# A change to a kernel

A Trainium2 kernel in Tile. Each change is traced through the code before it is run; then its result is given, and at the end why.

## The inputs

From the reference program:

~~~python
D_MODEL = 2048
BATCH = 1
SEQ = 512
DEPTH = 1
CHUNK = 64
EPS = 1e-6
MIX_WIDTH = D_MODEL
SSD_HEAD_DIM = 64
SSD_INNER = MIX_WIDTH // 2
SSD_HEADS = SSD_INNER // SSD_HEAD_DIM
SSD_GROUPS = 2
SSD_STATE = 128
SSD_CONV = 4
SSD_CONV_DIM = SSD_INNER + 2 * SSD_GROUPS * SSD_STATE
FOX_HEAD_DIM = 64
FOX_INNER = MIX_WIDTH - SSD_INNER
FOX_HEADS = FOX_INNER // FOX_HEAD_DIM
Q_BLOCK = 128
PEER_HEADS = 8
PEER_N_KEYS = 128
PEER_N_EXPERTS = PEER_N_KEYS * PEER_N_KEYS
PEER_KEY_DIM = 256
PEER_TOPK = 16
PEER_TOKEN_BLOCK = 128
IN_SPLITS = (SSD_INNER, SSD_CONV_DIM, SSD_HEADS, FOX_INNER, FOX_INNER, FOX_INNER, FOX_HEADS)
IN_PROJ_DIM = sum(IN_SPLITS)
kernel_name = "hymba_ssd_fox_peer_block"
_drawn_inputs = setup_inputs
def setup_inputs(seed: int = 0) -> dict:
    key = jax.random.key(seed)
    ks = jax.random.split(key, 20)
    f32 = jnp.float32
    nrm = lambda k, shape: jax.random.normal(k, shape, f32)
    dt0 = jnp.exp(jax.random.uniform(ks[5], (SSD_HEADS,), f32, np.log(1e-3), np.log(1e-1)))
    return {
        "x": nrm(ks[0], (BATCH, SEQ, D_MODEL)),
        "ln1_w": 1.0 + 0.02 * nrm(ks[1], (D_MODEL,)),
        "w_in": nrm(ks[2], (D_MODEL, IN_PROJ_DIM)) * D_MODEL ** -0.5,
        "conv_w": nrm(ks[3], (SSD_CONV, SSD_CONV_DIM)) * SSD_CONV ** -0.5,
        "conv_b": 0.02 * nrm(ks[4], (SSD_CONV_DIM,)),
        "dt_bias": dt0 + jnp.log(-jnp.expm1(-dt0)),
        "a_log": jnp.log(jax.random.uniform(ks[6], (SSD_HEADS,), f32, 1.0, 16.0)),
        "d_skip": 1.0 + 0.1 * nrm(ks[7], (SSD_HEADS,)),
        "ssd_norm_w": 1.0 + 0.02 * nrm(ks[8], (SSD_INNER,)),
        "fox_f_bias": jnp.linspace(1.0, 6.0, FOX_HEADS, dtype=f32) + 0.1 * nrm(ks[9], (FOX_HEADS,)),
        "w_out": nrm(ks[10], (MIX_WIDTH, D_MODEL)) * MIX_WIDTH ** -0.5,
        "ln2_w": 1.0 + 0.02 * nrm(ks[11], (D_MODEL,)),
        "peer_wq": nrm(ks[12], (D_MODEL, PEER_HEADS * PEER_KEY_DIM)) * D_MODEL ** -0.5,
        "peer_k1": nrm(ks[13], (PEER_HEADS, PEER_N_KEYS, PEER_KEY_DIM // 2)) * (PEER_KEY_DIM // 2) ** -0.5,
        "peer_k2": nrm(ks[14], (PEER_HEADS, PEER_N_KEYS, PEER_KEY_DIM // 2)) * (PEER_KEY_DIM // 2) ** -0.5,
        "peer_u": nrm(ks[15], (PEER_N_EXPERTS, D_MODEL)) * D_MODEL ** -0.5,
        "peer_v": nrm(ks[16], (PEER_N_EXPERTS, D_MODEL)) * PEER_HEADS ** -0.5,
        "lnf_w": 1.0 + 0.02 * nrm(ks[17], (D_MODEL,)),
    }
def setup_inputs(seed=0):
    import zlib
    import numpy as np
    out = dict(_drawn_inputs(seed))
    spreads = {}
    factors = {'ssd_norm_w': 8.366, 'lnf_w': 22.492, 'ln2_w': 14.494}
    for name, (base, spread) in spreads.items():
        noise = np.random.default_rng([zlib.crc32(name.encode()), seed]).standard_normal(out[name].shape)
        drawn = base * np.exp(spread * noise) if base else spread * noise
        out[name] = __import__('jax').numpy.asarray(drawn.astype(out[name].dtype))
    for name, factor in factors.items():
        out[name] = (out[name] * factor).astype(out[name].dtype)
    return out
~~~

## The kernel

This version passes the check below. Parts that the changes do not touch are left out, as marked.

~~~python
from contextlib import ExitStack
import numpy as np
import concourse.bass as bass
import concourse.tile as tile
from concourse import mybir
from concourse.masks import make_identity
F32 = mybir.dt.float32
F32R = mybir.dt.float32r
BF16 = mybir.dt.bfloat16
U32 = mybir.dt.uint32
AF = mybir.ActivationFunctionType
OP = mybir.AluOpType
AX = mybir.AxisListType
PSUM = bass.MemoryType.PSUM
DRAM = bass.MemoryType.DRAM
P = 128
T = 512
NT = 4
D = 2048
KC = 16
EPS = 1e-6
H = 16
HD = 64
PH = 8
TOPK = 16
NE = 16384
DT = 3
DN = DT * P
GB = 4
TG = 32
NTG = DN // TG
NEG = -3.0e38
LATE = 11
G_FIRST = 0.6
G_LAST = 0.6
LAG = 1
SIDE0 = -20.0
SIDE = 1.6
CAND = [16, 8, 5, 4, 3, 2, 2, 2] + [1] * 8
COFF = [int(s) for s in np.cumsum([0] + CAND)]
NCAND = COFF[-1]
B_DTF, B_SSD, B_QK, NWT = 0, 1, 13, 29
def bcast(ap, offset, dims):
    return bass.AP(tensor=ap.tensor, offset=ap.offset + offset, ap=[[0, P]] + dims)
class K:
    def __init__(self, tc, io, out, stop=None, dbg=None):
        self.tc, self.nc, self.io, self.out = tc, tc.nc, io, out
        self.stop, self.dbg = stop, dbg or {}
    def pool(self, es, name, bufs=1, space=None, **kw):
        if space is not None:
            kw["space"] = space
        if space is not DRAM:
            kw["reuse_waits"] = "tile"
        return es.enter_context(self.tc.tile_pool(name=name, bufs=bufs, **kw))
    def wload(self, src, shape, eng):
        nc = self.nc
        br, bh, bl = self.w_bufs
        raw = self.wp.tile(shape, F32, name="w_raw", tag="w_raw", bufs=br)
        nc.sync.dma_start(raw, src)
        hi = self.wp.tile(shape, F32R, name="w_hi", tag="w_hi", bufs=bh)
        lo = self.wp.tile(shape, F32R, name="w_lo", tag="w_lo", bufs=bl)
        nc.scalar.activation(hi, raw, AF.Copy)
        sub = eng.tensor_sub(lo, raw, hi.bitcast(F32))
        if eng is nc.gpsimd:
            self.pace = sub.ins
        else:
            self.pace_v = sub.ins
        return hi, lo
    def wpieces(self, src, n, piece, engines=None):
        nk, w = piece
        for i, k0 in enumerate(range(0, n, nk)):
            eng = engines[i % len(engines)] if engines else self.nc.vector
            hi, lo = self.wload(src[:, k0:k0 + nk, :], [P, nk, w], eng)
            for k in range(nk):
                yield k0 + k, hi[:, k, :], lo[:, k, :]
    def project_t(self, src, Th, Tl, ps=None):
        nc = self.nc
        if ps is None:
            ps = self.pp.tile([P, T], F32, name="mm", tag="mm", bufs=4)
        for kc, wh, wl in self.wpieces(src, KC, (8, P)):
            nc.tensor.matmul(ps, wh, Th[:, kc, :], start=(kc == 0), stop=False)
            nc.tensor.matmul(ps, wh, Tl[:, kc, :], start=False, stop=False)
            nc.tensor.matmul(ps, wl, Th[:, kc, :], start=False, stop=(kc == KC - 1))
        return ps
    def project_n(self, src, Th, Tl):
        nc = self.nc
        ps = [self.pp.tile([P, 512], F32, name="mm", tag="mm", bufs=4) for _ in range(NT)]
        for kc, wh, wl in self.wpieces(src, KC, (2, 512)):
            for t in range(NT):
                s = slice(t * P, (t + 1) * P)
                nc.tensor.matmul(ps[t], Th[:, kc, s], wh, start=(kc == 0), stop=False)
                nc.tensor.matmul(ps[t], Th[:, kc, s], wl, start=False, stop=False)
                nc.tensor.matmul(ps[t], Tl[:, kc, s], wh, start=False, stop=(kc == KC - 1))
        return ps
    def rstd(self, pool, ss, n, w, tag):
        nc = self.nc
        v = pool.tile([P, w], F32, name="rs_v", tag=tag + "v", bufs=2)
        r = pool.tile([P, w], F32, name="rs_r", tag=tag + "r", bufs=2)
        q = pool.tile([P, w], F32, name="rs_q", tag=tag + "q", bufs=2)
        nc.vector.tensor_scalar(v, ss, 1.0 / n, EPS, op0=OP.mult, op1=OP.add)
        nc.gpsimd.tensor_tensor(r, v, self.mhalf[:, :w], op=OP.pow)
        nc.vector.tensor_mul(q, r, r)
        nc.vector.tensor_mul(q, q, v)
        nc.vector.tensor_scalar(q, q, -0.5, 1.5, op0=OP.mult, op1=OP.add)
        nc.vector.tensor_mul(r, r, q)
        return r
    def to_T(self, src, t, Th, Tl, k0=0, n=KC):
        nc = self.nc
        for b in range(0, n, 4):
            tp = self.pp.tile([P, 4, P], F32, name="tp", tag="tp", bufs=2)
            for j in range(4):
                nc.tensor.transpose(tp[:, j, :], src[:, (b + j) * P:(b + j + 1) * P], self.ident)
            hs = Th[:, k0 + b:k0 + b + 4, t * P:(t + 1) * P]
            nc.scalar.activation(hs, tp, AF.Copy)
            nc.vector.tensor_sub(Tl[:, k0 + b:k0 + b + 4, t * P:(t + 1) * P], tp, hs.bitcast(F32))
    def lnrow(self, w):
        r = self.bp.tile([P, D], F32, name="lnrow", tag="lnrow", bufs=1)
        self.nc.sync.dma_start(r, bcast(w, 0, [[1, D]]))
        return r
    def new_T(self):
        return (self.tpool.tile([P, KC, T], F32R, name="T_hi", tag="T_hi", bufs=1),
                self.tpool.tile([P, KC, T], F32R, name="T_lo", tag="T_lo", bufs=1))
    def build(self):
        tc, nc = self.tc, self.nc
        with ExitStack() as es:
# ... lines 126 to 129 left out
            with ExitStack() as es_mid:
                with ExitStack() as es2:
# ... lines 132 to 134 left out
                    with ExitStack() as es3:
                        self.bp = self.pool(es3, "big")
                        self.front()
                        if self.stop == "front":
                            return
                        self.mid_split()
                    self.mid_out(es_mid)
                self.t2 = self.pool(es, "t2")
                self.sx = self.pool(es, "sx")
                self.mid_norm()
            self.wp = self.pool(es, "wpool2")
# ... lines 146 to 152 left out
    def dump(self, name, tile_ap):
        if name in self.dbg:
            self.nc.sync.dma_start(self.dbg[name], tile_ap)
    def consts(self):
        nc, io, cp = self.nc, self.io, self.cp
        self.ident = cp.tile([P, P], F32, name="ident")
        make_identity(nc, self.ident)
        self.identb = cp.tile([P, P], BF16, name="identb")
        nc.vector.tensor_copy(self.identb, self.ident)
        self.maskb = cp.tile([P, P], BF16, name="maskb")
# ... lines 163 to 165 left out
        self.maskT = cp.tile([P, P], F32, name="maskT")
# ... lines 167 to 169 left out
        self.iota = cp.tile([P, P], F32, name="iota")
        nc.gpsimd.iota(self.iota, pattern=[[1, P]], base=0, channel_multiplier=0,
                       allow_small_or_imprecise_dtypes=True)
        self.mhalf = cp.tile([P, 4], F32, name="mhalf")
        nc.vector.memset(self.mhalf, -0.5)
        self.convw = cp.tile([P, 12, 4], F32, name="convw")
        nc.scalar.dma_start(self.convw, io["conv_w"])
        self.convb = cp.tile([P, 12], F32, name="convb")
        nc.scalar.dma_start(self.convb, io["conv_b"])
        self.bias = cp.tile([64, 1], F32, name="bias")
# ... lines 180 to 182 left out
        self.sgn = cp.tile([64, 1], F32, name="sgn")
        nc.vector.memset(self.sgn[0:32, :], 1.0)
        nc.vector.memset(self.sgn[32:64, :], -1.0)
        self.alog = cp.tile([16, 1], F32, name="alog")
        nc.scalar.dma_start(self.alog, io["a_log"])
        self.dskip = cp.tile([P, H], F32, name="dskip")
        nc.scalar.dma_start(self.dskip, bcast(io["d_skip"], 0, [[1, H]]))
    def front(self):
        tc, nc, io = self.tc, self.nc, self.io
        Th, Tl = self.new_T()
        self.mixn = self.bp.tile([P, NT, 1024], F32, name="mixn", tag="mixn")
        self.mixf = self.bp.tile([P, 8, T], F32, name="mixf", tag="mixf")
        ln1 = self.lnrow(io["ln1_w"])
        with ExitStack() as es:
            xp = self.pool(es, "xp")
            for t in range(NT):
                xt = xp.tile([P, D], F32, name="xt", tag="xt", bufs=2)
                nc.sync.dma_start(xt, io["x"][t])
                jk = xp.tile([P, D], BF16, name="jk", tag="jk", bufs=2)
                ss = xp.tile([P, 1], F32, name="ss", tag="ss", bufs=2)
                nc.scalar.activation(jk, xt, AF.Square, accum_out=ss)
                r = self.rstd(xp, ss, D, 1, "n1")
                nc.vector.scalar_tensor_tensor(xt, xt, r, ln1, op0=OP.mult, op1=OP.mult)
                self.to_T(xt, t, Th, Tl)
            self.dtf(Th, Tl, xp)
        with ExitStack() as es:
            sp = self.pool(es, "ssd")
            for g in range(2):
                self.ssd(g, Th, Tl, sp)
        self.fox_v(Th, Tl)
        with ExitStack() as es:
            fp = self.pool(es, "fox")
            for hp in range(8):
                self.fox(hp, Th, Tl, fp)
        self.dump("mixn", self.mixn)
        self.dump("mixf", self.mixf)
    def dtf(self, Th, Tl, xp):
        nc, io, cp = self.nc, self.io, self.cp
        ps = self.project_t(io["wT"][B_DTF], Th, Tl)
        N = 64
        new = lambda n: xp.tile([N, T], F32, name=n, tag=n)
        v, e, s, s2, p = new("dv"), new("de"), new("dsx"), new("ds2"), new("dp")
        nc.vector.tensor_scalar(v, ps[:N, :], self.bias, self.sgn, op0=OP.add, op1=OP.mult)
        nc.vector.scalar_tensor_tensor(e, v, -1.0, v, op0=OP.mult, op1=OP.max)
        nc.scalar.activation(e, e, AF.Exp, scale=-1.0)
        nc.vector.tensor_scalar(s, e, 2.0, None, op0=OP.add)
        nc.vector.reciprocal(s, s)
        nc.vector.tensor_mul(s, s, e)
        nc.vector.tensor_mul(s2, s, s)
        nc.vector.tensor_scalar(p, s2, 1.0 / 19, None, op0=OP.mult)
        for c in (17, 15, 13, 11, 9, 7, 5, 3):
            nc.vector.scalar_tensor_tensor(p, p, 1.0 / c, s2, op0=OP.add, op1=OP.mult)
        nc.vector.scalar_tensor_tensor(p, p, 1.0, s, op0=OP.add, op1=OP.mult)
        nc.vector.tensor_scalar(p, p, 2.0, None, op0=OP.mult)
        sp = xp.tile([N, T], F32, name="softp")
        nc.vector.scalar_tensor_tensor(sp, v, 0.0, p, op0=OP.max, op1=OP.add)
        ab = xp.tile([N, T], F32, name="ab")
        nc.vector.memset(ab, 0.0)
        A = xp.tile([16, 1], F32, name="Aneg")
        nc.scalar.activation(A, self.alog, AF.Exp)
        nc.vector.tensor_scalar(e[0:16, :], sp[0:16, :], A, -1.0, op0=OP.mult, op1=OP.mult)
        ones = xp.tile([N, T], F32, name="ones", tag="ones")
        nc.vector.memset(ones, 1.0)
        for c in range(NT):
            s_ = slice(c * P, (c + 1) * P)
            nc.vector.tensor_tensor_scan(ab[0:16, s_], ones[0:16, s_], e[0:16, s_], 0.0,
                                         op0=OP.mult, op1=OP.add)
        nc.vector.tensor_tensor_scan(ab[32:48, :], ones[32:48, :], sp[32:48, :], 0.0,
                                     op0=OP.mult, op1=OP.subtract)
        self.rows = self.dp.tile([N, T], F32, name="rows")
        nc.scalar.dma_start(self.rows, ab)
        self.nab = cp.tile([P, NT, N], F32, name="nab")
        self.nsp = cp.tile([P, NT, N], F32, name="nsp")
        for src, dst in ((ab, self.nab), (sp, self.nsp)):
            tp = self.pp.tile([P, NT, N], F32, name="tp", tag="tp", bufs=2)
            for c in range(NT):
                nc.tensor.transpose(tp[:, c, :], src[:, c * P:(c + 1) * P], self.ident[:N, :N])
            nc.vector.tensor_copy(dst, tp)
        self.eac = cp.tile([P, NT, H], F32, name="eac")
        nc.scalar.activation(self.eac, self.nab[:, :, 0:16], AF.Exp)
        self.dump("ab", ab)
        self.dump("sp", sp)
    def conv(self, blk, ps, pool, tag):
        nc = self.nc
        acc = pool.tile([P, T], F32, name="cv_" + tag, tag="cv_" + tag, bufs=2 if tag == "x" else 1)
        w = lambda k: self.convw[:, blk, k:k + 1]
        nc.vector.tensor_scalar(acc, ps, w(3), self.convb[:, blk:blk + 1], op0=OP.mult, op1=OP.add)
        for k in range(3):
            n = 3 - k
            nc.vector.scalar_tensor_tensor(acc[:, n:], ps[:, :T - n], w(k), acc[:, n:],
                                           op0=OP.mult, op1=OP.add)
        nc.scalar.activation(acc, acc, AF.Silu)
        return acc
    def ssd(self, g, Th, Tl, sp):
        nc, io = self.nc, self.io
        wT = io["wT"]
        b0 = B_SSD + 6 * g
        R = 8
        CT = self.conv(10 + g, self.project_t(wT[b0 + 1], Th, Tl), sp, "C")
        BT = self.conv(8 + g, self.project_t(wT[b0], Th, Tl), sp, "B")
        Bn = sp.tile([P, NT, P], F32, name="Bn", tag="Bn")
        tp = self.pp.tile([P, NT, P], F32, name="tp", tag="tp", bufs=2)
# ... lines 285 to 287 left out
        xs = sp.tile([P, NT, 512], F32, name="xs", tag="xs")
        for j in range(4):
            xT = self.conv(4 * g + j, self.project_t(wT[b0 + 2 + j], Th, Tl), sp, "x")
            tp = self.pp.tile([P, NT, P], F32, name="tp", tag="tp", bufs=2)
# ... lines 292 to 298 left out
        nw = sp.tile([P, 512], F32, name="nw", tag="nw")
        nc.sync.dma_start(nw, bcast(io["ssd_norm_w"], g * 512, [[1, 512]]))
        ss = sp.tile([P, NT], F32, name="sss", tag="sss")
# ... lines 302 to 304 left out
        for c in range(NT):
            arow = sp.tile([P, R, P], F32, name="arow", tag="arow", bufs=1)
# ... lines 307 to 309 left out
            cd = sp.tile([P, R], F32, name="cd", tag="cd", bufs=2)
            dc = sp.tile([P, R], F32, name="dc", tag="dc", bufs=2)
# ... lines 312 to 317 left out
            cb = self.pp.tile([P, P], F32, name="at", tag="at", bufs=2)
            cs = slice(c * P, (c + 1) * P)
            nc.tensor.matmul(cb, BT[:, cs], CT[:, cs], start=True, stop=True)
            cbm = sp.tile([P, P], F32, name="cbm", tag="cbm", bufs=2)
            nc.vector.tensor_mul(cbm, cb, self.maskT)
            M = sp.tile([P, R, P], F32, name="M", tag="M", bufs=1)
            nc.vector.tensor_mul(M, arow, cbm[:, None, :].to_broadcast([P, R, P]))
            xdt = sp.tile([P, 512], F32, name="xdt", tag="xdt", bufs=1)
            nc.vector.tensor_mul(hv(xdt), hv(xs[:, c, :]), hb(dtn))
            yd = self.pp.tile([P, 512], F32, name="at", tag="at", bufs=2)
# ... lines 328 to 330 left out
            y = sp.tile([P, 512], F32, name="y", tag="y", bufs=2)
            nc.vector.tensor_mul(hv(y), hv(xs[:, c, :]), hb(self.dskip[:, g * R:(g + 1) * R]))
            nc.vector.tensor_add(y, y, yd)
            if c:
                yo = self.pp.tile([P, 512], F32, name="at", tag="at", bufs=2)
                nc.tensor.matmul(yo, CT[:, cs], prev, start=True, stop=True)
                tmp = sp.tile([P, 512], F32, name="yt", tag="yt", bufs=1)
                nc.vector.tensor_mul(hv(tmp), hv(yo), hb(self.eac[:, c, g * R:(g + 1) * R]))
                nc.vector.tensor_add(y, y, tmp)
            if c < NT - 1:
                nc.vector.tensor_mul(hv(xdt), hv(xdt), hb(dc))
                st = self.pp.tile([P, 512], F32, name="at", tag="at", bufs=2)
                nc.tensor.matmul(st, Bn[:, c, :], xdt, start=True, stop=True)
                new = sp.tile([P, 512], F32, name="prev", tag="prev", bufs=2)
# ... lines 345 to 356 left out
    def fox_v(self, Th, Tl):
        nc = self.nc
        self.vn = self.bp.tile([P, NT, 1024], F32, name="vn", tag="vn")
        for i in range(2):
            ps = self.project_n(self.io["wN"][2 + i], Th, Tl)
            for t in range(NT):
                nc.scalar.activation(self.vn[:, t, i * 512:(i + 1) * 512], ps[t], AF.Copy)
    def fox(self, hp, Th, Tl, fp):
        nc, io = self.nc, self.io
        q = fp.tile([P, T], F32, name="fq", tag="fq", bufs=2)
        k = fp.tile([P, T], F32, name="fk", tag="fk", bufs=2)
        nc.scalar.activation(q, self.project_t(io["wT"][B_QK + 2 * hp], Th, Tl), AF.Copy, scale=HD ** -0.5)
        nc.scalar.activation(k, self.project_t(io["wT"][B_QK + 2 * hp + 1], Th, Tl), AF.Copy)
        yT = self.pp.tile([P, T], F32, name="mm", tag="mm", bufs=4)
        for hh in range(2):
            h = 2 * hp + hh
            rs = slice(hh * HD, (hh + 1) * HD)
            crow = fp.tile([P, T], F32, name="crow", tag="crow", bufs=2)
            nc.sync.dma_start(crow, bcast(self.rows, (32 + h) * T, [[1, T]]))
            pT = fp.tile([P, NT, T], F32, name="pT", tag="pT", bufs=2)
            for t in range(NT):
                qe = (t + 1) * P
                S = self.pp.tile([P, T], F32, name="at", tag="at", bufs=2)
                ts_ = slice(t * P, qe)
                nc.tensor.matmul(S[:, :qe], q[rs, ts_], k[rs, :qe], start=True, stop=False,
                                 skip_group_check=True)
                nc.tensor.matmul(S[:, ts_], self.identb, self.maskb, start=False, stop=True,
                                 skip_group_check=True)
                pr = fp.tile([P, T], F32, name="pr", tag="pr", bufs=3)
                nc.vector.scalar_tensor_tensor(pr[:, :qe], S[:, :qe], self.nab[:, t, 32 + h:33 + h],
                                               crow[:, :qe], op0=OP.add, op1=OP.subtract)
                mx = fp.tile([P, 1], F32, name="mx", tag="mx", bufs=4)
                nc.vector.tensor_reduce(mx, pr[:, :qe], axis=AX.X, op=OP.max, negate=True)
                sm = fp.tile([P, 1], F32, name="sm", tag="sm", bufs=4)
                nc.scalar.activation(pr[:, :qe], pr[:, :qe], AF.Exp, bias=mx, accum_out=sm)
                nc.vector.reciprocal(sm, sm)
                nc.vector.tensor_scalar(pr[:, :qe], pr[:, :qe], sm, None, op0=OP.mult)
                tp = self.pp.tile([P, NT, P], F32, name="tp", tag="tp", bufs=2)
                for c in range(t + 1):
                    nc.tensor.transpose(tp[:, c, :], pr[:, c * P:(c + 1) * P], self.ident)
                nc.scalar.activation(pT[:, :t + 1, ts_], tp[:, :t + 1, :], AF.Copy)
                for c in range(t + 1):
                    nc.tensor.matmul(yT[rs, ts_], self.vn[:, c, h * HD:(h + 1) * HD], pT[:, c, ts_],
                                     start=(c == 0), stop=(c == t), skip_group_check=True)
        nc.vector.tensor_copy(self.mixf[:, hp, :], yT)
    def mid_split(self):
        nc = self.nc
        self.mixT = Th, Tl = self.new_T()
        for t in range(NT):
            self.to_T(self.mixn[:, t, :], t, Th, Tl, 0, 8)
        for c in range(8):
            nc.scalar.activation(Th[:, 8 + c, :], self.mixf[:, c, :], AF.Copy)
            nc.vector.tensor_sub(Tl[:, 8 + c, :], self.mixf[:, c, :], Th[:, 8 + c, :].bitcast(F32))
    def mid_out(self, es):
        nc, io = self.nc, self.io
        mp = self.mp = self.pool(es, "mid", side="right")
        self.ln2 = mp.tile([P, D], F32, name="ln2")
        nc.sync.dma_start(self.ln2, bcast(io["ln2_w"], 0, [[1, D]]))
        self.x1d = [self.dp.tile([P, D], F32, name=f"x1d{t}") for t in range(NT)]
        self.x1 = x1 = [mp.tile([P, D], F32, name=f"x1_{t}") for t in range(NT)]
        self.ss2 = ss = [mp.tile([P, 4], F32, name=f"ss2_{t}") for t in range(NT)]
        for dc in range(4):
            cs = slice(dc * 512, (dc + 1) * 512)
            for t in range(NT):
                nc.sync.dma_start(x1[t][:, cs], io["x"][t][:, cs])
            ps = self.project_n(io["wo"][dc], *self.mixT)
            for t in range(NT):
                nc.vector.tensor_add(x1[t][:, cs], x1[t][:, cs], ps[t])
                nc.scalar.dma_start(self.x1d[t][:, cs], x1[t][:, cs])
                jk = mp.tile([P, 512], BF16, name="jk2", tag="jk2", bufs=2)
                nc.scalar.activation(jk, x1[t][:, cs], AF.Square, accum_out=ss[t][:, dc:dc + 1])
    def mid_norm(self):
        nc, mp, x1 = self.nc, self.mp, self.x1
        self.T2 = [self.t2.tile([P, KC, DN], F32R, name=f"T2{n}") for n in "hl"]
        self.T3 = [self.sx.tile([P, KC, P], F32R, name=f"T3{n}", tag="row", bufs=2) for n in "hl"]
        self.h2n = self.sx.tile([P, D], F32, name="h2n")
        for t in range(NT):
            sm = mp.tile([P, 1], F32, name="sm2", tag="sm2", bufs=2)
            nc.vector.reduce_sum(sm, self.ss2[t], axis=AX.X)
            r = self.rstd(mp, sm, D, 1, "n2")
            o = self.h2n if t == DT else x1[t]
            nc.vector.scalar_tensor_tensor(o, x1[t], r, self.ln2, op0=OP.mult, op1=OP.mult)
            if t < DT:
                self.to_T(o, t, *self.T2)
            else:
                self.to_T(o, 0, *self.T3)
    def scores(self, tk):
        nc, io = self.nc, self.io
        kT = self.sx.tile([P, 16, P], F32, name="kT", tag="S", bufs=4)
        nc.sync.dma_start(kT, io["kT"])
        v = [tk.tile([P, PH, 2, TOPK], F32, name=f"tk_v{t}") for t in range(NT)]
        iu = [tk.tile([P, PH, 2, TOPK], U32, name=f"tk_iu{t}") for t in range(NT)]
        for c4 in range(4):
            qp = [self.pp.tile([P, DN], F32, name="mm", tag="mm", bufs=4) for _ in range(4)]
            q3 = self.pp.tile([P, 512], F32, name="at", tag="at", bufs=2)
            for kc, wh, wl in self.wpieces(io["wq"][c4], KC, (2, 512), (nc.vector, nc.gpsimd)):
                f, l = kc == 0, kc == KC - 1
                for j in range(4):
                    c = slice(j * P, (j + 1) * P)
                    nc.tensor.matmul(qp[j], wh[:, c], self.T2[0][:, kc, :], start=f, stop=False)
                    nc.tensor.matmul(qp[j], wh[:, c], self.T2[1][:, kc, :], start=False, stop=False)
                    nc.tensor.matmul(qp[j], wl[:, c], self.T2[0][:, kc, :], start=False, stop=l)
                nc.tensor.matmul(q3, self.T3[0][:, kc, :], wh, start=f, stop=False)
                nc.tensor.matmul(q3, self.T3[0][:, kc, :], wl, start=False, stop=False)
                nc.tensor.matmul(q3, self.T3[1][:, kc, :], wh, start=False, stop=l)
            qn = tk.tile([P, 512], F32, name="qn", tag="tk_oh", bufs=5)
            nc.scalar.activation(qn, q3, AF.Copy)
            tp = self.pp.tile([P, 4, P], F32, name="tp", tag="tp", bufs=2)
            for j in range(4):
                nc.tensor.transpose(tp[:, j, :], qn[:, j * P:(j + 1) * P], self.ident)
            for j in range(4):
                hh = c4 * 4 + j
                q = tk.tile([P, T], F32, name="pq", tag="tk_oh", bufs=5)
                nc.scalar.activation(q[:, :DN], qp[j], AF.Copy)
                nc.scalar.activation(q[:, DN:], tp[:, j, :], AF.Copy)
                sp = self.pp.tile([P, NT, P], F32, name="at", tag="at", bufs=2)
                for t in range(NT):
                    nc.tensor.matmul(sp[:, t, :], q[:, t * P:(t + 1) * P], kT[:, hh, :], start=True, stop=True)
                S = tk.tile([P, NT, P], F32, name="S", tag="tk_oh", bufs=5)
                nc.scalar.activation(S, sp, AF.Copy)
                for t in (3, 0, 1, 2):
                    self.top16(tk, S[:, t, :], v[t][:, hh // 2, hh % 2, :], iu[t][:, hh // 2, hh % 2, :], "mr1")
        return v, iu
    def top16(self, pool, S, v, i, tag):
        nc = self.nc
        w = S.shape[-1]
        s2 = pool.tile([P, w], F32, name="mr", tag=tag, bufs=2)
        nc.vector.max(out=v[:, 0:8], in_=S)
        nc.vector.max_index(out=i[:, 0:8], in_max=v[:, 0:8], in_values=S)
        nc.vector.match_replace(out=s2, in_to_replace=v[:, 0:8], in_values=S, imm_value=NEG)
        nc.vector.max(out=v[:, 8:16], in_=s2)
        nc.vector.max_index(out=i[:, 8:16], in_max=v[:, 8:16], in_values=s2)
    def topk(self, t, up, v, iu, res):
        nc = self.nc
        new = lambda n, shape, dt=F32, b=1: up.tile(shape, dt, name=n, tag=n, bufs=b)
# ... lines 492 to 496 left out
        for src, dst in ((v, cand), (ix, code)):
# ... lines 498 to 523 left out
        sm = new("tk_sm", [P, PH])
        nc.vector.reduce_sum(sm, g, axis=AX.X)
# ... lines 526 to 533 left out
    def gates(self, t, up, res):
        nc = self.nc
        new = lambda n, shape, dt=F32, b=1: up.tile(shape, dt, name=n, tag=n, bufs=b)
# ... lines 537 to 542 left out
        def turn():
            tp = self.pp.tile([P, 3, P], F32, name="tp", tag="tp", bufs=2)
            for j, src in enumerate((fi[:, 0, :], fi[:, 1, :], res["g"])):
                nc.tensor.transpose(tp[:, j, :], src, self.ident)
            nc.scalar.activation(tr, tp, AF.Copy)
        yield 1.0, turn
        yield None, None
        for p in range(P // TG):
            gb = [self.sx.tile([P, 64, TG], F32, name="gb", tag="S", bufs=4) for _ in range(2)]
            for k4 in range(0, TG, 4):
                A = up.tile([P, 4, P], F32, name="ga_A", tag="tk_oh", bufs=5)
                B = up.tile([P, 4, P], F32, name="ga_B", tag="tk_oh", bufs=5)
# ... lines 555 to 560 left out
                def mm(A=A, B=B, k4=k4, gb=gb, p=p):
                    tag = "at" if k4 % 8 else "tp"
                    ps = self.pp.tile([P, 4, P], F32, name=tag, tag=tag, bufs=2)
                    for k in range(4):
                        nc.tensor.matmul(ps[:, k, :], B[:, k, :], A[:, k, :], start=True, stop=True)
                    for i in range(2):
                        nc.scalar.activation(gb[i][:, :, k4:k4 + 4],
                                             ps[:, :, i * 64:(i + 1) * 64].rearrange("p k n -> p n k"), AF.Copy)
                    if k4 + 4 == TG:
                        for i in range(2):
                            nc.scalar.dma_start(self.Gd[:, t * (P // TG) + p, i * 64:(i + 1) * 64, :], gb[i])
                yield 1.6, mm
    def gather(self):
        nc, io = self.nc, self.io
        act = self.cp.tile([P, P], F32, name="act")
        def rows(src, j):
            row = self.sx.tile([P, D], F32, name="row", tag="row", bufs=2)
            with self.tc.issue_after(self.pace):
                nc.gpsimd.indirect_dma_start(out=row, out_offset=None, in_=src,
                                             in_offset=bass.IndirectOffsetOnAxis(ap=self.idx3[:, j:j + 1], axis=0))
            return row
        def dot(row, j):
            nc.vector.scalar_tensor_tensor(row, row, 1.0, self.h2n, op0=OP.mult, op1=OP.mult,
                                           accum_out=act[:, j:j + 1])
        def add(row, j):
            nc.vector.scalar_tensor_tensor(self.x2[DT], row, act[:, j:j + 1], self.x2[DT],
                                           op0=OP.mult, op1=OP.add)
        for src, use in ((io["u"], dot), (io["v"], add)):
# ... lines 589 to 599 left out
    def peer_init(self):
        self.NG = P // GB
        self.Gd = self.dp.tile([P, NTG, P, TG], F32, name="Gd")
        self.Ad = {}
        self.idx3 = self.cp.tile([P, P], U32, name="idx3")
        self.g3 = self.cp.tile([P, P], F32, name="g3")
        self.ga = None
        self.left = 2 * P
        self.todo = LATE * GB * (G_FIRST + G_LAST) + (self.NG - LATE) * GB * 2
        self.owed = 0.0
    def tick(self, share=1.0):
        self.todo -= share
        if self.ga is None:
            return
        self.owed += share * self.left / max(self.todo - 2, 1)
        while self.owed >= 1 and self.left:
            self.owed -= 1
            self.left -= 1
            next(self.ga, None)
    def up(self, gi, engines, side=None):
        nc = self.nc
        Th, Tl = self.T2
        A = self.sx.tile([P, GB, DN], F32, name="A", tag="A", bufs=2)
        for i in range(GB):
            ps = self.pp.tile([P, DN], F32, name="at", tag="at", bufs=2) if side is None else \
                self.pp.tile([P, DN], F32, name="mm", tag="mm", bufs=4)
# ... lines 626 to 634 left out
    def peer_prologue(self, tk, top):
# ... lines 636 to 657 left out
        m, state, later = main(), {"due": SIDE0, "on": True}, []
        def side():
            for w in later[:]:
                w[0] -= 1
# ... lines 662 to 674 left out
        with self.tc.manual_schedule(engines={nc.tensor.engine}):
            while state["on"]:
                A = self.up(gi, (nc.gpsimd,), side)
                self.Ad[gi] = self.dp.tile([P, GB, DN], F32, name=f"Ad{gi}")
# ... lines 679 to 681 left out
    def down(self, gi, A, fu, share=1.0):
        nc, io = self.nc, self.io
        G = fu.tile([P, NTG, GB, TG], F32, name="G", tag="G", bufs=1)
# ... lines 685 to 687 left out
        Wh = fu.tile([P, GB, DN], F32R, name="Wh", tag="Wh", bufs=2)
        Wl = fu.tile([P, GB, DN], F32R, name="Wl", tag="Wl", bufs=2)
        nc.scalar.activation(Wh, A, AF.Copy)
        nc.vector.tensor_sub(Wl, A, Wh.bitcast(F32))
        rows = io["v"][gi * GB * P:(gi + 1) * GB * P, :].rearrange("(b p) d -> p b d", p=P)
        for dc in range(4):
# ... lines 694 to 696 left out
            for t in range(DT):
                ps = self.pp.tile([P, 512], F32, name="mm", tag="mm", bufs=4)
# ... lines 699 to 706 left out
    def peer(self, es, first):
        nc, io = self.nc, self.io
        fu = self.pool(es, "fu")
        self.x2 = [self.sx.tile([P, D], F32, name="x2", tag="S", bufs=4) for _ in range(NT)]
        for t in range(NT):
            nc.scalar.dma_start(self.x2[t], self.x1d[t])
        before = None
        for gi in range(first, self.NG):
            A = self.up(gi, (nc.vector, nc.gpsimd))
# ... lines 716 to 718 left out
        for gi in range(first):
            A = self.sx.tile([P, GB, DN], F32, name="A", tag="A", bufs=2)
# ... lines 721 to 726 left out
        lnf = self.sx.tile([P, D], F32, name="lnf", tag="row", bufs=2)
        nc.scalar.dma_start(lnf, bcast(io["lnf_w"], 0, [[1, D]]))
        for t in (DT,) + tuple(range(DT)):
            x2 = self.x2[t]
            sm = fu.tile([P, 1], F32, name="sm3", tag="sm3", bufs=2)
            jk = self.sx.tile([P, D], BF16, name="jk3", tag="row", bufs=2)
# ... lines 733 to 736 left out
def build(tc, io, out, stop=None, dbg=None):
    K(tc, io, out, stop, dbg).build()
def layout(a):
# ... lines 740 to 750 left out
    t3 = lambda m: m.reshape(KC, P, -1).transpose(1, 0, 2)
# ... lines 752 to 755 left out
    out["wo"] = np.stack([t3(f["w_out"][:, i * 512:(i + 1) * 512]) for i in range(4)])
# ... lines 757 to 770 left out
def kernel(**inputs):
# ... lines 772 to 774 left out
    arrays, io = {}, {}
    for name, a in layout(inputs).items():
        arrays[f"in_{name}_dram"] = a
        io[name] = nc.dram_tensor(f"in_{name}_dram", a.shape, mybir.dt.from_np(a.dtype),
                                  kind="ExternalInput").ap()
    out = nc.dram_tensor("out_0_dram", (NT, P, D), F32, kind="ExternalOutput").ap()
# ... lines 781 to 785 left out
~~~

## The check

Each version is built for the chip and then run in the instruction-level simulator with its race detector on. The run must end, and the outputs must be finite and agree with the reference within bounds. A version can fail by a data race, a semaphore race, a deadlock, NaN or inf, wrong values, a read of memory that it has not written, or a refusal by the build. The simulator fills memory that was never written with NaN and refuses most reads of bytes that still belong to an earlier tile. Tile gives a tile its slot at its first write; tiles of one tag take their slots in the order in which the code first writes them, while other ready work may be reordered; a deadlock over slots is found when the kernel is built.

## Change 1, to the kernel above

~~~diff
--- before.py
+++ after.py
@@ -73,16 +73,17 @@
             hi, lo = self.wload(src[:, k0:k0 + nk, :], [P, nk, w], eng)
             for k in range(nk):
                 yield k0 + k, hi[:, k, :], lo[:, k, :]
-    def project_t(self, src, Th, Tl, ps=None):
-        nc = self.nc
-        if ps is None:
-            ps = self.pp.tile([P, T], F32, name="mm", tag="mm", bufs=4)
+    def project_t(self, src, Th, Tl, slot=None):
+        nc = self.nc
+        ps = self.pp.tile([P, T], F32, name="mm", tag="mm", bufs=4)
         for kc, wh, wl in self.wpieces(src, KC, (8, P)):
             nc.tensor.matmul(ps, wh, Th[:, kc, :], start=(kc == 0), stop=False)
             nc.tensor.matmul(ps, wh, Tl[:, kc, :], start=False, stop=False)
             nc.tensor.matmul(ps, wl, Th[:, kc, :], start=False, stop=(kc == KC - 1))
+            if slot and kc % 4 == 3:
+                slot()
         return ps
-    def project_n(self, src, Th, Tl):
+    def project_n(self, src, Th, Tl, slot=None):
         nc = self.nc
         ps = [self.pp.tile([P, 512], F32, name="mm", tag="mm", bufs=4) for _ in range(NT)]
         for kc, wh, wl in self.wpieces(src, KC, (2, 512)):
@@ -91,6 +92,8 @@
                 nc.tensor.matmul(ps[t], Th[:, kc, s], wh, start=(kc == 0), stop=False)
                 nc.tensor.matmul(ps[t], Th[:, kc, s], wl, start=False, stop=False)
                 nc.tensor.matmul(ps[t], Tl[:, kc, s], wh, start=False, stop=(kc == KC - 1))
+            if slot:
+                slot(kc)
         return ps
     def rstd(self, pool, ss, n, w, tag):
         nc = self.nc
@@ -134,12 +137,10 @@
                     self.tpool = self.pool(es2, "tpool")
                     with ExitStack() as es3:
                         self.bp = self.pool(es3, "big")
-                        self.front()
-                        if self.stop == "front":
-                            return
-                        self.mid_split()
-                    self.mid_out(es_mid)
-                self.t2 = self.pool(es, "t2")
+                        with ExitStack() as es_fox:
+                            self.front(es_fox)
+                            first = self.mid_first(es)
+                    self.mid(es_mid, es, first)
                 self.sx = self.pool(es, "sx")
                 self.mid_norm()
             self.wp = self.pool(es, "wpool2")
@@ -187,33 +188,42 @@
         nc.scalar.dma_start(self.alog, io["a_log"])
         self.dskip = cp.tile([P, H], F32, name="dskip")
         nc.scalar.dma_start(self.dskip, bcast(io["d_skip"], 0, [[1, H]]))
-    def front(self):
+    def front(self, es_fox):
         tc, nc, io = self.tc, self.nc, self.io
         Th, Tl = self.new_T()
         self.mixn = self.bp.tile([P, NT, 1024], F32, name="mixn", tag="mixn")
         self.mixf = self.bp.tile([P, 8, T], F32, name="mixf", tag="mixf")
-        ln1 = self.lnrow(io["ln1_w"])
         with ExitStack() as es:
             xp = self.pool(es, "xp")
             for t in range(NT):
-                xt = xp.tile([P, D], F32, name="xt", tag="xt", bufs=2)
-                nc.sync.dma_start(xt, io["x"][t])
-                jk = xp.tile([P, D], BF16, name="jk", tag="jk", bufs=2)
-                ss = xp.tile([P, 1], F32, name="ss", tag="ss", bufs=2)
-                nc.scalar.activation(jk, xt, AF.Square, accum_out=ss)
-                r = self.rstd(xp, ss, D, 1, "n1")
-                nc.vector.scalar_tensor_tensor(xt, xt, r, ln1, op0=OP.mult, op1=OP.mult)
-                self.to_T(xt, t, Th, Tl)
+                xt = xp.tile([P, D], F32, name="xt", tag="xt", bufs=3)
+                jk = xp.tile([P, 512], BF16, name="jk", tag="jk", bufs=2)
+                ss = xp.tile([P, 5], F32, name="ss", tag="ss", bufs=2)
+                for c in range(4):
+                    cs = slice(c * 512, (c + 1) * 512)
+                    nc.sync.dma_start(xt[:, cs], io["x"][t][:, cs])
+                    nc.scalar.activation(jk, xt[:, cs], AF.Square, accum_out=ss[:, c:c + 1])
+                if t == 0:
+                    ln1 = self.lnrow(io["ln1_w"])
+                nc.vector.reduce_sum(ss[:, 4:5], ss[:, 0:4], axis=AX.X)
+                r = self.rstd(xp, ss[:, 4:5], D, 1, "n1")
+                for c in range(4):
+                    cs = slice(c * 512, (c + 1) * 512)
+                    nc.vector.scalar_tensor_tensor(xt[:, cs], xt[:, cs], r, ln1[:, cs], op0=OP.mult, op1=OP.mult)
+                    self.to_T(xt[:, cs], t, Th, Tl, 4 * c, 4)
             self.dtf(Th, Tl, xp)
         with ExitStack() as es:
             sp = self.pool(es, "ssd")
             for g in range(2):
                 self.ssd(g, Th, Tl, sp)
         self.fox_v(Th, Tl)
-        with ExitStack() as es:
-            fp = self.pool(es, "fox")
-            for hp in range(8):
-                self.fox(hp, Th, Tl, fp)
+        fp = self.pool(es_fox, "fox")
+        self.fox_steps = self.fox(fp)
+        qk = self.fox_qk(0, Th, Tl, fp, None)
+        for hp in range(8):
+            self.fox_in = (hp,) + qk
+            if hp < 7:
+                qk = self.fox_qk(hp + 1, Th, Tl, fp, lambda: next(self.fox_steps, None))
         self.dump("mixn", self.mixn)
         self.dump("mixf", self.mixf)
     def dtf(self, Th, Tl, xp):
@@ -361,85 +371,130 @@
             ps = self.project_n(self.io["wN"][2 + i], Th, Tl)
             for t in range(NT):
                 nc.scalar.activation(self.vn[:, t, i * 512:(i + 1) * 512], ps[t], AF.Copy)
-    def fox(self, hp, Th, Tl, fp):
+    def fox_qk(self, hp, Th, Tl, fp, slot):
         nc, io = self.nc, self.io
         q = fp.tile([P, T], F32, name="fq", tag="fq", bufs=2)
         k = fp.tile([P, T], F32, name="fk", tag="fk", bufs=2)
-        nc.scalar.activation(q, self.project_t(io["wT"][B_QK + 2 * hp], Th, Tl), AF.Copy, scale=HD ** -0.5)
-        nc.scalar.activation(k, self.project_t(io["wT"][B_QK + 2 * hp + 1], Th, Tl), AF.Copy)
-        yT = self.pp.tile([P, T], F32, name="mm", tag="mm", bufs=4)
-        for hh in range(2):
+        nc.scalar.activation(q, self.project_t(io["wT"][B_QK + 2 * hp], Th, Tl, slot), AF.Copy, scale=HD ** -0.5)
+        nc.scalar.activation(k, self.project_t(io["wT"][B_QK + 2 * hp + 1], Th, Tl, slot), AF.Copy)
+        return q, k
+    def fox(self, fp):
+        nc = self.nc
+        waiting = []
+        def unit(hp, q, k, hh, t, crow):
             h = 2 * hp + hh
             rs = slice(hh * HD, (hh + 1) * HD)
-            crow = fp.tile([P, T], F32, name="crow", tag="crow", bufs=2)
-            nc.sync.dma_start(crow, bcast(self.rows, (32 + h) * T, [[1, T]]))
-            pT = fp.tile([P, NT, T], F32, name="pT", tag="pT", bufs=2)
-            for t in range(NT):
-                qe = (t + 1) * P
-                S = self.pp.tile([P, T], F32, name="at", tag="at", bufs=2)
-                ts_ = slice(t * P, qe)
-                nc.tensor.matmul(S[:, :qe], q[rs, ts_], k[rs, :qe], start=True, stop=False,
-                                 skip_group_check=True)
-                nc.tensor.matmul(S[:, ts_], self.identb, self.maskb, start=False, stop=True,
-                                 skip_group_check=True)
-                pr = fp.tile([P, T], F32, name="pr", tag="pr", bufs=3)
-                nc.vector.scalar_tensor_tensor(pr[:, :qe], S[:, :qe], self.nab[:, t, 32 + h:33 + h],
-                                               crow[:, :qe], op0=OP.add, op1=OP.subtract)
-                mx = fp.tile([P, 1], F32, name="mx", tag="mx", bufs=4)
-                nc.vector.tensor_reduce(mx, pr[:, :qe], axis=AX.X, op=OP.max, negate=True)
-                sm = fp.tile([P, 1], F32, name="sm", tag="sm", bufs=4)
-                nc.scalar.activation(pr[:, :qe], pr[:, :qe], AF.Exp, bias=mx, accum_out=sm)
-                nc.vector.reciprocal(sm, sm)
-                nc.vector.tensor_scalar(pr[:, :qe], pr[:, :qe], sm, None, op0=OP.mult)
-                tp = self.pp.tile([P, NT, P], F32, name="tp", tag="tp", bufs=2)
-                for c in range(t + 1):
-                    nc.tensor.transpose(tp[:, c, :], pr[:, c * P:(c + 1) * P], self.ident)
-                nc.scalar.activation(pT[:, :t + 1, ts_], tp[:, :t + 1, :], AF.Copy)
-                for c in range(t + 1):
-                    nc.tensor.matmul(yT[rs, ts_], self.vn[:, c, h * HD:(h + 1) * HD], pT[:, c, ts_],
-                                     start=(c == 0), stop=(c == t), skip_group_check=True)
-        nc.vector.tensor_copy(self.mixf[:, hp, :], yT)
-    def mid_split(self):
-        nc = self.nc
+            qe = (t + 1) * P
+            ts_ = slice(t * P, qe)
+            S = self.pp.tile([P, T], F32, name="at", tag="at", bufs=2)
+            nc.tensor.matmul(S[:, :qe], q[rs, ts_], k[rs, :qe], start=True, stop=False, skip_group_check=True)
+            nc.tensor.matmul(S[:, ts_], self.identb, self.maskb, start=False, stop=True, skip_group_check=True)
+            pr = fp.tile([P, T], F32, name="pr", tag="pr", bufs=4)
+            nc.vector.scalar_tensor_tensor(pr[:, :qe], S[:, :qe], self.nab[:, t, 32 + h:33 + h],
+                                           crow[:, :qe], op0=OP.add, op1=OP.subtract)
+            mx = fp.tile([P, 1], F32, name="mx", tag="mx", bufs=4)
+            nc.vector.tensor_reduce(mx, pr[:, :qe], axis=AX.X, op=OP.max, negate=True)
+            sm = fp.tile([P, 1], F32, name="sm", tag="sm", bufs=4)
+            nc.scalar.activation(pr[:, :qe], pr[:, :qe], AF.Exp, bias=mx, accum_out=sm)
+            nc.vector.reciprocal(sm, sm)
+            nc.vector.tensor_scalar(pr[:, :qe], pr[:, :qe], sm, None, op0=OP.mult)
+            yield
+            yield
+            tp = self.pp.tile([P, NT, P], F32, name="tp", tag="tp", bufs=2)
+            for c in range(t + 1):
+                nc.tensor.transpose(tp[:, c, :], pr[:, c * P:(c + 1) * P], self.ident)
+            pT = fp.tile([P, NT, P], F32, name="pT", tag="pT", bufs=3)
+            nc.scalar.activation(pT[:, :t + 1, :], tp[:, :t + 1, :], AF.Copy)
+            yield
+            yT = self.pp.tile([P, P], F32, name="tp", tag="tp", bufs=2)
+            for c in range(t + 1):
+                nc.tensor.matmul(yT[rs, :], self.vn[:, c, h * HD:(h + 1) * HD], pT[:, c, :],
+                                 start=(c == 0), stop=(c == t), skip_group_check=True)
+            nc.vector.tensor_copy(self.mixf[rs, hp, ts_], yT[rs, :])
+        def advance():
+            for u in waiting[:]:
+                if next(u, 0) == 0:
+                    waiting.remove(u)
+        while True:
+            hp, q, k = self.fox_in
+            for hh in range(2):
+                crow = fp.tile([P, T], F32, name="crow", tag="crow", bufs=2)
+                nc.sync.dma_start(crow, bcast(self.rows, (32 + 2 * hp + hh) * T, [[1, T]]))
+                for t in range(NT):
+                    advance()
+                    waiting.append(unit(hp, q, k, hh, t, crow))
+                    next(waiting[-1])
+                    yield
+            if hp == 7:
+                break
+        while waiting:
+            advance()
+            yield
+    def mid_first(self, es):
+        nc, io = self.nc, self.io
         self.mixT = Th, Tl = self.new_T()
+        def split(slot, c):
+            nc.scalar.activation(Th[:, slot, :], self.mixf[:, c, :], AF.Copy)
+            nc.vector.tensor_sub(Tl[:, slot, :], self.mixf[:, c, :], Th[:, slot, :].bitcast(F32))
+        for c in range(6):
+            split(c, c)
+        def slot(kc):
+            if kc < 4:
+                for t in (2 * (kc % 2), 2 * (kc % 2) + 1):
+                    self.to_T(self.mixn[:, t, (kc // 2) * 512:(kc // 2 + 1) * 512], t, Th, Tl, 7 + 4 * (kc // 2), 4)
+            if kc == 4:
+                split(6, 6)
+            if next(self.fox_steps, 0) == 0 and not done:
+                done.append(1)
+                split(15, 7)
+        done = []
+        self.hp = self.pool(es, "h2p", side="right")
+        self.xin = self.hp.tile([P, NT, 512], F32, name="xin", tag="h2n", bufs=1)
         for t in range(NT):
-            self.to_T(self.mixn[:, t, :], t, Th, Tl, 0, 8)
-        for c in range(8):
-            nc.scalar.activation(Th[:, 8 + c, :], self.mixf[:, c, :], AF.Copy)
-            nc.vector.tensor_sub(Tl[:, 8 + c, :], self.mixf[:, c, :], Th[:, 8 + c, :].bitcast(F32))
-    def mid_out(self, es):
+            nc.sync.dma_start(self.xin[:, t, :], io["x"][t][:, 0:512])
+        return self.project_n(io["wo"][0], Th, Tl, slot)
+    def mid(self, es, es_t2, first):
         nc, io = self.nc, self.io
+        self.t2 = self.pool(es_t2, "t2", side="right")
         mp = self.mp = self.pool(es, "mid", side="right")
-        self.ln2 = mp.tile([P, D], F32, name="ln2")
-        nc.sync.dma_start(self.ln2, bcast(io["ln2_w"], 0, [[1, D]]))
+        ln2 = mp.tile([P, D], F32, name="ln2")
+        nc.sync.dma_start(ln2, bcast(io["ln2_w"], 0, [[1, D]]))
         self.x1d = [self.dp.tile([P, D], F32, name=f"x1d{t}") for t in range(NT)]
         self.x1 = x1 = [mp.tile([P, D], F32, name=f"x1_{t}") for t in range(NT)]
-        self.ss2 = ss = [mp.tile([P, 4], F32, name=f"ss2_{t}") for t in range(NT)]
+        self.ss2 = ss = mp.tile([P, NT, 4], F32, name="ss2")
         for dc in range(4):
             cs = slice(dc * 512, (dc + 1) * 512)
+            if dc:
+                for t in range(NT):
+                    nc.sync.dma_start(x1[t][:, cs], io["x"][t][:, cs])
+            ps = self.project_n(io["wo"][dc], *self.mixT) if dc else first
             for t in range(NT):
-                nc.sync.dma_start(x1[t][:, cs], io["x"][t][:, cs])
-            ps = self.project_n(io["wo"][dc], *self.mixT)
-            for t in range(NT):
-                nc.vector.tensor_add(x1[t][:, cs], x1[t][:, cs], ps[t])
+                nc.vector.tensor_add(x1[t][:, cs], x1[t][:, cs] if dc else self.xin[:, t, :], ps[t])
                 nc.scalar.dma_start(self.x1d[t][:, cs], x1[t][:, cs])
                 jk = mp.tile([P, 512], BF16, name="jk2", tag="jk2", bufs=2)
-                nc.scalar.activation(jk, x1[t][:, cs], AF.Square, accum_out=ss[t][:, dc:dc + 1])
+                nc.scalar.activation(jk, x1[t][:, cs], AF.Square, accum_out=ss[:, t, dc:dc + 1])
+                eng = nc.gpsimd if dc < 3 else nc.vector
+                eng.tensor_mul(x1[t][:, cs], x1[t][:, cs], ln2[:, cs])
     def mid_norm(self):
         nc, mp, x1 = self.nc, self.mp, self.x1
         self.T2 = [self.t2.tile([P, KC, DN], F32R, name=f"T2{n}") for n in "hl"]
         self.T3 = [self.sx.tile([P, KC, P], F32R, name=f"T3{n}", tag="row", bufs=2) for n in "hl"]
-        self.h2n = self.sx.tile([P, D], F32, name="h2n")
+        self.h2n = self.hp.tile([P, D], F32, name="h2n", tag="h2n", bufs=1)
+        sm = mp.tile([P, NT], F32, name="sm2")
+        nc.vector.reduce_sum(sm, self.ss2, axis=AX.X)
+        r = self.rstd(mp, sm, D, NT, "n2")
         for t in range(NT):
-            sm = mp.tile([P, 1], F32, name="sm2", tag="sm2", bufs=2)
-            nc.vector.reduce_sum(sm, self.ss2[t], axis=AX.X)
-            r = self.rstd(mp, sm, D, 1, "n2")
             o = self.h2n if t == DT else x1[t]
-            nc.vector.scalar_tensor_tensor(o, x1[t], r, self.ln2, op0=OP.mult, op1=OP.mult)
-            if t < DT:
-                self.to_T(o, t, *self.T2)
-            else:
-                self.to_T(o, 0, *self.T3)
+            for c in range(4):
+                cs = slice(c * 512, (c + 1) * 512)
+                if c < 2:
+                    nc.scalar.activation(o[:, cs], x1[t][:, cs], AF.Copy, scale=r[:, t:t + 1])
+                else:
+                    nc.vector.tensor_scalar(o[:, cs], x1[t][:, cs], r[:, t:t + 1], None, op0=OP.mult)
+                if t < DT:
+                    self.to_T(o[:, cs], t, *self.T2, 4 * c, 4)
+                else:
+                    self.to_T(o[:, cs], 0, *self.T3, 4 * c, 4)
     def scores(self, tk):
         nc, io = self.nc, self.io
         kT = self.sx.tile([P, 16, P], F32, name="kT", tag="S", bufs=4)
@@ -753,7 +808,8 @@
     out["wT"] = np.stack([t3(c) for c in cols])
     nat = [w[:, s:s + 512] for s in (0, 512, 4624, 5136)]
     out["wN"] = np.stack([t3(c) for c in nat])
-    out["wo"] = np.stack([t3(f["w_out"][:, i * 512:(i + 1) * 512]) for i in range(4)])
+    order = [8, 9, 10, 11, 12, 13, 14, 0, 1, 2, 3, 4, 5, 6, 7, 15]
+    out["wo"] = np.stack([t3(f["w_out"][:, i * 512:(i + 1) * 512])[:, order, :] for i in range(4)])
     out["wq"] = np.stack([t3(f["peer_wq"][:, i * 512:(i + 1) * 512]) for i in range(4)])
     out["x"] = f["x"].reshape(NT, P, D)
     out["conv_w"] = f["conv_w"].reshape(4, 12, P).transpose(2, 1, 0)
~~~

### Trace

1. Hunks, in order.
 - `project_t`/`project_n` gain `slot` callbacks; the `ps` argument goes.
 - `build` nests `es_fox`, calls `mid_first(es)` inside it, then `mid` after `es3` closes.
 - `front`: `xt` has 3 slots, `jk` is 512 wide, `ss` is `[P, 5]`, and the norm goes by 512-column pieces.
 - `fox` becomes a generator: `pr` 4 slots, `pT` `[P, NT, P]` with 3, `yT` moves from tag `mm` to `tp`.
 - `mid_first`: chunk order permuted, `xin` in new right-side pool `h2p`.
 - `mid`: `t2` moves to the right side, `ln2` multiplied in early.
 - `mid_norm`: one rstd for four tiles; `h2n` shares a slot with `xin`.
 - `layout`: `wo` chunks reordered.

2. Front norm. Each `c` writes `ss[:, c:c+1]`, then `reduce_sum(ss[:, 4:5], ss[:, 0:4])` reads only written columns. `ln1` is made at `t == 0` before its first read. `to_T(xt[:, cs], t, Th, Tl, 4*c, 4)` runs once with b=0, reads columns 0..511 of the slice and writes chunks 4c..4c+3. For c=3 that is 12..15. All 16 chunks are covered.

3. Does the generator read the right `fox_in`? `project_t` calls `slot` at kc 3, 7, 11, 15, so each `fox_qk` gives 8 steps; one head pair has 2*4 = 8 yields. At hp=0 steps 1..8 run with `fox_in=(0,..)`. Step 9 comes in `fox_qk(2)`, after `self.fox_in = (1,) + qk`; the generator then leaves its loops and rereads it. At hp=6 steps 49..56 run. At hp=7 `fox_in` is set and no step runs. The phases line up, and step 57 reads pair 7.

4. Unit life. Unit n makes S and `pr` at step n, idles at n+1, transposes and writes `pT` at n+2, and makes `yT` and finishes at n+3. `next(u, 0) == 0` is true only at exhaustion, since a yield gives None. The list is copied by `waiting[:]`, so removal is safe.
 - `pr`: units n, n-1, n-2 are live, 3 of 4 slots.
 - `pT`: written at n+2, read at n+3, so at most 2 of 3.
 - `mx`, `sm`, `crow` are last read before the first yield of the unit that uses them.
 - `fq`/`fk`, 2 slots: q of pair hp+1 is written while pair hp runs, over pair hp-1, whose last S matmul was issued in the previous eight steps.
No slot needs a release that is coded later.

5. PSUM: mm 4, at 2, tp 2 fill 8 banks. `project_t` or `project_n` holds mm tiles across slots; do steps inside ask for mm? No: S uses `at`, and the transposes and `yT` use `tp`. Each tp tile is drained within the same step (`activation(pT...)`, `tensor_copy(self.mixf...)`), so the next write only waits on work already coded. No slot cycle arises.

6. `yT[rs, :]`: `start=(c == 0)` clears bits of the bank in the quadrants written, per the Trainium skill's PSUM page. Each unit has its own bank tile, and only `yT[rs, :]` is read, which the matmuls wrote. `pT[:, c, :]` for c ≤ t was written by `pT[:, :t + 1, :]`. The copy to `mixf[rs, hp, ts_]` keeps start partition 0 or 64 on both sides.

7. Are mixf chunks complete when split? Pair 5 is units 41..48; the last ends at step 51, before `mid_first`. So `split(0..5)` reads complete data. Pair 6 is units 49..56, ending at step 59. In `mid_first`, kc=0 gives step 57, and kc=3 gives 60; `split(6, 6)` comes at kc=4, after that, and chunk 6 is read at kc=6. Pair 7: unit 64 is issued at kc=7 and ends at step 67, kc=10. Step 68 at kc=11 exhausts the generator and runs `split(15, 7)`; chunk 15 is read at kc=15. `done` stops repeats, and is bound before the call.

8. mixn: kc=0 does t 0,1 and kc=1 does t 2,3 of columns 0..511 into chunks 7..10; kc=2,3 do columns 512..1023 into 11..14. First read is at kc=7. Every chunk is written before it is read.

9. Is the permutation consistent? Chunks 0..6 hold mixf 0..6, weight rows 8..14; chunks 7..14 hold mixn, rows 0..7; chunk 15 holds mixf 7, row 15. `order` is exactly `[8..14, 0..7, 15]`, 16 distinct entries, applied to axis 1 of `[P, KC, n]`. `mid` uses the same `mixT` for dc 1..3, and all four `wo` blocks are permuted.

10. `new_T` again with bufs=1: the first write in `split(0, 0)` waits for readers of the old T tiles, the projections of pair 7, all coded earlier. Remaining fox steps read q, k, `vn`, `nab` and others, but not the T tiles. No cycle.

11. `xin`: loaded by four DMAs before its read; read at dc=0 of `mid` with `first[t]`, still-live mm tiles. dc=1 `project_n` takes the mm slots after those adds. `h2n` is first written in `mid_norm`, after the last `xin` read, so the single slot passes on.

12. `mid` math. x1 is summed, stored to `x1d`, squared into `ss2`, and only then multiplied by `ln2` in place; Tile orders the in-place write after both reads, the DMA included. The GpSimd operands are all SBUF; dc=3 goes to VectorE. Later `x1 * r` gives the same product as x1*r*ln2. `reduce_sum` of `[P, 4, 4]` on X gives `[P, 4]`; `mhalf` is `[P, 4]`, so w=4 fits. `scale=r[:, t:t+1]` is a `[P, 1]` pointer scalar, legal on ScalarE.

13. `mid_norm` chunks: T2 gets t 0..2 at columns up to 383, T3 gets column block 0. For c=0..3 all 16 chunks are written. `*self.T2, 4 * c, 4` binds Th, Tl, k0, n correctly.

14. Pool nesting. On the right the order is h2p (es), t2 (es), mid (es_mid); mid leaves first. On the left, fox leaves before big, then tpool. The earlier code already closed the left tpool with the right mid open, so sides stack separately.

15. Space. Fox phase: T 64 KiB, big 56, fox 26, h2p 8 = 154, against 154 before. `mid` phase: 64 + 8 + 48 (t2) + about 42 = 162 KiB plus constants and the weight pool. Growth is about 8 KiB over the old printed peak. `w_bufs` is in left-out lines of `build`, so the total cannot be formed; this stays a residual risk.

16. Names: `mid_out`, `mid_split`, `self.ln2` have no printed user left. A caller passing `ps` to `project_t` could only be in left-out lines. The early `dump` of `mixf` acts only with dbg.

17. Weighing. No printed line yields a fault. The riskiest new access is the read of mixf pair 7 by `split(15, 7)`; the test `next(self.fox_steps, 0) == 0` closes it, met at kc=11, before chunk 15 is used. The main doubt is SBUF space with t2 beside the T tiles. The forecast is a pass.

Verdict before the run: it passes the check (chance of passing: 82 in 100).

### Result

The version passed the check.

## Why change 1 passed

A near version deadlocked:

~~~text
DeadlockException: Deadlock detected!
Tile mm_4812 (needed by I-4959, InstMatmult from kernel.py::410) is waiting for a slot of tag 'mm' (without tag= or offset=, a tile's tag is its name) of pool 'ps' (bufs=4); all of that tag's slots are held by mm_4776, mm_4777, mm_4778, mm_4779.
Tile pT_5035 (needed by I-5036, InstActivation from kernel.py::407) is waiting for a slot of tag 'pT' (without tag= or offset=, a tile's tag is its name) of pool 'fox' (bufs=3); all of that tag's slots are held by pT_4920, pT_4963, pT_5002.
[cut]
~~~

From that version to this one (the hunks that bear on the fault; 5 others are left out):

~~~diff
--- before.py
+++ after.py
@@ -382,5 +382,5 @@
         nc = self.nc
         waiting = []
-        def unit(hp, q, k, hh, t, crow, yT):
+        def unit(hp, q, k, hh, t, crow):
             h = 2 * hp + hh
             rs = slice(hh * HD, (hh + 1) * HD)
@@ -407,9 +407,9 @@
             nc.scalar.activation(pT[:, :t + 1, :], tp[:, :t + 1, :], AF.Copy)
             yield
+            yT = self.pp.tile([P, P], F32, name="tp", tag="tp", bufs=2)
             for c in range(t + 1):
-                nc.tensor.matmul(yT[rs, ts_], self.vn[:, c, h * HD:(h + 1) * HD], pT[:, c, :],
+                nc.tensor.matmul(yT[rs, :], self.vn[:, c, h * HD:(h + 1) * HD], pT[:, c, :],
                                  start=(c == 0), stop=(c == t), skip_group_check=True)
-            if hh == 1 and t == NT - 1:
-                nc.vector.tensor_copy(self.mixf[:, hp, :], yT)
+            nc.vector.tensor_copy(self.mixf[rs, hp, ts_], yT[rs, :])
         def advance():
             for u in waiting[:]:
@@ -418,5 +418,4 @@
         while True:
             hp, q, k = self.fox_in
-            yT = self.pp.tile([P, T], F32, name="mm", tag="mm", bufs=4)
             for hh in range(2):
                 crow = fp.tile([P, T], F32, name="crow", tag="crow", bufs=2)
@@ -424,5 +423,5 @@
                 for t in range(NT):
                     advance()
-                    waiting.append(unit(hp, q, k, hh, t, crow, yT))
+                    waiting.append(unit(hp, q, k, hh, t, crow))
                     next(waiting[-1])
                     yield
~~~

The change runs Fox steps inside open projections. Steps 57 to 68 fall within `project_n(io["wo"][0], ...)`, which holds all four `mm` slots past `kc == KC - 1`. An `mm` tile first written by a step there, on which the projection's own matmuls depend, could never get a slot. The deciding line is `yT = self.pp.tile([P, P], F32, name="tp", tag="tp", bufs=2)`, drained in the same step by `nc.vector.tensor_copy(self.mixf[rs, hp, ts_], yT[rs, :])`.

The near version made `yT` with `tag="mm"` once per head pair and copied it only at `hh == 1 and t == NT - 1`. For pair 7 its first matmul lies inside `project_n`. The message shows this: mm_4812, needed by I-4959, waits while mm_4776 to mm_4779 hold the tag. Those four are very likely the projection's tiles. Their final matmuls read chunk 15, which `split(15, 7)` fills from `mixf` of pair 7, which in turn needs that `yT`. The wait on pT is a consequence: the stalled `yT` matmuls are the readers that would free pT_4920, pT_4963 and pT_5002.

In the earlier kernel `fox` took its `mm` tile only after its two projections had ended. The rule, slots freed only after their last use and a cycle found at build, comes from the stated check and the message.

On a chip. No chip run of this version is shown, and a pass in the simulator leaves that open.

The trace in hindsight. The forecast was right. Step 5 decided it: it asked whether any step inside an open projection asks for `mm`, and found only `at` and `tp`, each drained at once. Steps 3, 4 and 7 support it with step counts that recount correctly.

Step 15 is false: "Growth is about 8 KiB over the old printed peak". It took the Fox phase, 154 KiB, as the peak. Counting `big` at 56 KiB as it does, the old ssd phase has 64 + 56 + about 41 from printed tiles = about 161 KiB, so 162 is growth of about 1 KiB.

Steps 15 and 16 rested partly on left-out lines. The pass settles that the space fits and that no unseen caller breaks the build.

To carry over. When work is interleaved into a loop that holds every slot of a PSUM tag until its end, check that no interleaved step first writes a tile of that tag, the step that straddles into the next loop included.
